# A change to a kernel

A Trainium2 kernel in raw Bass. Each change is traced through the code before it is run; then its result is given, and at the end why.

## The inputs

From the reference program:

~~~python
D_MODEL = 1024
BATCH = 1
SEQ = 512
DEPTH = 2
DEC_BATCH = 1
DEC_SEQ = 32
PAST_LEN = 256
CHUNK = 64
Q_BLOCK = 128
N_MEM = 256
MEM_HEADS = 4
MEM_HEAD = D_MODEL // MEM_HEADS
MEM_SCALE = MEM_HEAD ** -0.5
RG_WIDTH = D_MODEL // 4
RG_BLOCKS = 4
RG_BLOCK = RG_WIDTH // RG_BLOCKS
CONV_W = 4
LRU_C = 8.0
RW_HEADS = 4
RW_HEAD = 64
RW_WIDTH = RW_HEADS * RW_HEAD
RW_DECAY_LORA = 32
RW_A_LORA = 32
RW_G_LORA = 64
RW_IN = 3 * RW_WIDTH + RW_DECAY_LORA + RW_A_LORA + RW_G_LORA
RW_SPLITS = [RW_WIDTH, 2 * RW_WIDTH, 3 * RW_WIDTH, 3 * RW_WIDTH + RW_DECAY_LORA,
             3 * RW_WIDTH + RW_DECAY_LORA + RW_A_LORA]
GN_EPS = 64e-5
L2_EPS = 1e-12
MLA_HEADS = 8
QK_NOPE = 64
QK_ROPE = 32
V_HEAD = 64
Q_LORA = 256
KV_LORA = 128
MLA_IN = Q_LORA + KV_LORA + QK_ROPE
MLA_WIDTH = MLA_HEADS * V_HEAD
MLA_SCALE = (QK_NOPE + QK_ROPE) ** -0.5
ROPE_BASE = 10000.0
MIX_IN = 2 * RG_WIDTH + RW_IN + MLA_IN
MIX_SPLITS = [RG_WIDTH, 2 * RG_WIDTH, 2 * RG_WIDTH + RW_IN]
EPS = 1e-6
~~~

The reference program's inputs, by name, type and shape:

~~~text
x_prompt: float32 [1, 512, 1024]
x_sample: float32 [1, 32, 1024]
state_rg_conv: float32 [2, 1, 3, 256]
state_rg_h: float32 [2, 1, 256]
state_rw_shift: float32 [2, 1, 896]
state_rw_wkv: float32 [2, 1, 4, 64, 64]
cache_mla_ckv: float32 [2, 1, 256, 128]
cache_mla_krope: float32 [2, 1, 256, 32]
cache_mem_k: float32 [2, 1, 256, 4, 256]
cache_mem_v: float32 [2, 1, 256, 4, 256]
mem_prompt: float32 [1, 256, 1024]
norm_mix: float32 [2, 1024]
w_in: float32 [2, 1024, 1824]
rg_conv_w: float32 [2, 4, 256]
rg_conv_b: float32 [2, 256]
rg_wa: float32 [2, 4, 64, 64]
rg_ba: float32 [2, 256]
rg_wx: float32 [2, 4, 64, 64]
rg_bx: float32 [2, 256]
rg_lambda: float32 [2, 256]
rw_mu: float32 [2, 896]
rw_w0: float32 [2, 256]
rw_w2: float32 [2, 32, 256]
rw_a0: float32 [2, 256]
rw_a2: float32 [2, 32, 256]
rw_g2: float32 [2, 64, 256]
rw_k_k: float32 [2, 256]
rw_k_a: float32 [2, 256]
rw_r_k: float32 [2, 4, 64]
rw_gn_w: float32 [2, 256]
rw_gn_b: float32 [2, 256]
mla_q_norm: float32 [2, 256]
mla_kv_norm: float32 [2, 128]
mla_w_uq: float32 [2, 256, 8, 96]
mla_w_uk: float32 [2, 128, 8, 64]
mla_w_uv: float32 [2, 128, 8, 64]
w_out: float32 [2, 1024, 1024]
norm_mem: float32 [2, 1024]
norm_mem_kv: float32 [2, 1024]
mem_w_q: float32 [2, 1024, 4, 256]
mem_w_k: float32 [2, 1024, 4, 256]
mem_w_v: float32 [2, 1024, 4, 256]
mem_w_o: float32 [2, 4, 256, 1024]
norm_ffn: float32 [2, 1024]
ffn_w1: float32 [2, 1024, 4096]
ffn_w2: float32 [2, 4096, 1024]
norm_final: float32 [1024]
~~~

## The kernel

This version passes the check below. Parts that the changes do not touch are left out, as marked.

~~~python
import numpy as np
import concourse.bass as bass
from concourse import mybir
from contextlib import ExitStack
DEPTH, SEQ, DEC, PAST, D = 2, 512, 32, 256, 1024
T = SEQ + DEC
HALF_T = T // 2
KT = D // 128
MEM, MHEADS = 256, 4
RG_COLS, CONV = 2, 4
RGW = (CONV - 1) + SEQ + (CONV - 1) + DEC
XCW = RGW - (CONV - 1)
XH = XCW // 2 + 1
RWT = 7
RWW = 1 + SEQ + 1 + DEC
CH = 64
GRP = 128
NG = SEQ // GRP + 1
FR = SEQ + CH
# ... lines 20 to 24 left out
KEYS = T + PAST
# ... lines 26 to 124 left out
PIECES = [(0, T // 2), (T // 2, T), (0, SEQ), (SEQ, KEYS)]
# ... lines 126 to 157 left out
def _rec_steps():
# ... lines 159 to 170 left out
    for pair in zip(*lanes):
        slots += pair
# ... lines 173 to 185 left out
    return order
TURNS = _turns()
CROSSES = sum(levels_of(g) - 1 for g in range(NG))
PER_LAYER = {
    "sq_ready": 24, "sq_added": 21, "rms_sum": 3, "rms_rstd": 3, "h_hi": 32, "h_ready": 32,
    "f_raw": 8, "f_mixed": 8, "f_hi": 8, "f_ready": 8, "f_mixed_hi": 4, "f_mixed_ready": 4,
    "comb": 4 * SEVENS, "f_a1": SEVENS, "f_u2": SEVENS, "f_u3": SEVENS, "f_c11": SEVENS, "f_c22": SEVENS,
    "f_c21": SEVENS, "f_c12": SEVENS,
    "frames_zeroed": 1, "rows_kept": 2,
    "rg_conv": 1, "rg_z": 4, "rg_a": 2, "rg_scan": 1, "rg_gates": 1, "rg_gelu_in": 1, "rg_gelu": 1, "rg_ix": 1, "rg_ln": 1, "rg_q": 1,
    "rg_sq": 1, "rg_done": 1,
    "low_ready": 1, "low_tanh": 1, "low_z": 4, "low_gate": 4, "kk_raw": 1, "kk_sq": 1, "kk_sum": 2,
    "kk_rstd": 1, "rk_ready": 1, "rk_sum": 2, "bonus": 2,
    "decay_cum": 2, "decay_exp": 2, "factors": 1,
    "tok_T": NG, "tok_out": NG, "score_l": NG, "score_l_out": NG, "score_m": NG, "score_m_out": NG,
    "cross": CROSSES, "cross_out": CROSSES, "merge": CROSSES + NG, "merge_out": CROSSES + NG,
    "mv": NG, "mv_out": NG, "solve": NG, "solve_out": NG, "blocks": NG, "blocks_out": NG,
# ... lines 203 to 212 left out
def build(nc, wall, lw_d, vec_d, cst_d, x_d, mem_d, mks_d, mvs_d, outs):
# ... lines 214 to 218 left out
    with ctx:
        base = nc.sbuf_base + -nc.sbuf_base % 32
        def place(name, col, shape, dtype):
            return nc.alloc_sbuf_tensor_at(name, shape, dtype, offset=base + 4 * col)
# ... lines 223 to 225 left out
        col = {}
        def carve(at, limit, **shapes):
            got = []
            for name, shape in shapes.items():
                col[name] = at
                got.append(place(name, at, (128,) + shape, F32)[(slice(None),) * (len(shape) + 1)])
                at += int(np.prod(shape))
                at += -at % 8
            assert at - 7 <= limit, (at, limit)
            col["end"] = at
            return got
        xT, hT, ring, lw, vec, derv, cst, rs, stat, last_rows, mrs = carve(
            0, ARENA, xT=(8, T), hT=(8, T), ring=(RING, 8, 128), lw=(NLW,), vec=(DEPTH, NV), derv=(DEPTH, 12),
            cst=(NCST,), rs=(T,), stat=(64,), last_rows=(30,), mrs=(MEM,))
        FIX = col["end"]
        hL = place("hL", col["hT"], [128, 8, T], F32R)
# ... lines 242 to 244 left out
        MIX = FIX + 8 * T + HALVES * 1024
        xs, kk, cq, ckv, kr, rg, gate, raw, ell, bneg, aq, ak, aP, aPT = carve(
            MIX, ARENA, xs=(RWT, FR), kk=(2, FR), cq=(2, T), ckv=(T,), kr=(T,), rg=(2, RGW), gate=(2, T),
            raw=(RWT, RWW), ell=(2, FR), bneg=(2, FR), aq=(2, T), ak=(2, KEYS), aP=(2, 512), aPT=(2, 512))
        ringR = place("ringR", col["ring"], [128, RING, 1024], F32R)
        lwL = place("lwL", col["lw"], [128, NLW], F32R)
        cqL = place("cqL", col["cq"], [128, 2, T], F32R)
        aqH = place("aqH", col["aq"], [128, 2, T], F32R)
        aqL = place("aqL", col["hT"], [128, 2, T], F32R)
        akH = place("akH", col["ak"], [128, 2, KEYS], F32R)
        akL1 = place("akL1", col["xs"], [128, KEYS], F32R)
        aPTf, = carve(col["aPT"], ARENA, aPTf=(1024,))
        odd_turned, = carve(col["kk"] + 512, col["cq"], odd_turned=(384,))
        k_prompt, = carve(col["xs"] + 2 * FR, col["kk"], k_prompt=(SEQ,))
        k_others, = carve(col["rg"] + 792, col["gate"] + 64, k_others=(KEYS - SEQ,))
        av, = carve(col["raw"] - 1024, col["ell"] - 2 * T, av=(7, 512))
        bonus, = carve(col["ell"] - 2 * T, col["ell"], bonus=(2, T))
        ra, rix, ru, e1, et = carve(col["aq"], ARENA - 1096, ra=(2, XCW), rix=(2, XCW), ru=(2, XCW), e1=(2, T),
                                    et=(T,))
        gx, lat_sq, lat_r, e2 = carve(col["aq"], ARENA - 1096, gx=(2, T), lat_sq=(3, T), lat_r=(2, T), e2=(2, T))
        xc, = carve(ARENA - 1096, ARENA, xc=(2, XCW))
        rh = rgo = xc[:, :, 0:T]
        afr, bf, be = carve(FIX, MIX, afr=(2, 2, FR), bf=(2, FR), be=(2, FR))
        SIDE = HALVES * 512
        KF = [col["end"], FIX + 8 * T + SIDE + 448]
        kf = place("kf", KF[0], [128, 2, KF[1] - KF[0]], F32)[:, :, 0:FR]
        P0, = carve(KF[0] + FR, MIX, P=(4, CH))
        KE = [col["end"], KF[1] + FR]
        ke = place("ke", KE[0], [128, 2, KE[1] - KE[0]], F32)[:, :, 0:FR]
        assert KF[0] >= FIX + 8 * T and KF[0] + FR <= FIX + 8 * T + 1024 <= KE[0] and KE[0] + FR <= FIX + 8 * T + 2048
        assert KF[1] + FR <= FIX + 8 * T + SIDE + 1024 <= KE[1] and KE[1] + FR <= FIX + 8 * T + SIDE + 2048
        assert all(HALF[l * NU + 12 + i] == 2 * i for l in range(DEPTH) for i in range(3))
# ... lines 277 to 283 stand in the diff
        ctx1 += carve(col["rg"], col["gate"] + 64, TK1=(3, 256), decay=(NCH, 2))
        ctx1 += carve(col["kk"], col["cq"], BK1=(2, 256))
        decay = ctx1.pop(5)
        LG, MG, XX, P, TK, BK = ([a, b] for a, b in zip(ctx0, ctx1))
        yrw = hT[:, 2:4, :]
        mem32, = carve(MIX, ARENA, mem32=(8, MEM))
        msq, = carve(MIX + 8 * MEM, ARENA, msq=(8, MEM))
        memL = place("memL", MIX, [128, 8, MEM], F32R)
        memH = place("memH", MIX + 8 * MEM, [128, 8, MEM], F32R)
        oT, mq, mks, mvs, mkp, mvp, mP, mPT, sq = carve(
            MIX, ARENA, oT=(8, T), mq=(8, T), mks=(8, MEM), mvs=(2, D), mkp=(8, MEM), mvp=(2, D), mP=(3, 256),
            mPT=(2, 2, T), sq=(2, T))
        hb, = carve(MIX, col["sq"], hb=(7, 4, HALF_T))
        hbL = place("hbL", MIX, [128, 7, 4, HALF_T], F32R)
        hbH = place("hbH", MIX + 28 * HALF_T, [128, 7, 4, HALF_T], F32R)
        hid_odd = place("hid_odd", col["lw"] + NLW - 8 * T, [128, 8, T], F32)[:, :, :]
        hidL_odd = place("hidL_odd", col["lw"] + NLW - 8 * T, [128, 8, T], F32R)
        hidH_odd = place("hidH_odd", MIX + 56 * HALF_T, [128, 8, T], F32R)
        assert MIX + 56 * HALF_T + 8 * T <= col["sq"]
# ... lines 303 to 306 left out
        sums, = carve(col["sq"] + 2 * T, ARENA, sums=(2, 512))
        hid, hidL, hidH = (hT, hid_odd), (hL, hidL_odd), (hH, hidH_odd)
        PS = ctx.enter_context(nc.psum_tensor("PS", [128, 8 * 512], F32))
        def C(name, a, b, rows=slice(0, 128)):
            return cst[rows, CST[name] + a:CST[name] + b]
# ... lines 312 to 319 left out
        def pair(ap, n=2):
            return ap.rearrange("p (a b) -> p a b", a=n)
        ident, ones, bones = (C(n, 0, 128) for n in ("ident", "ones", "bones"))
# ... lines 323 to 346 left out
        vstep, astep, setup_abs, setup_exp, setup_vec = (
            sem(n) for n in ("vstep", "astep", "setup_abs", "setup_exp", "setup_vec"))
        s = {n: sem(n) for n in PER_LAYER}
        before = dict(sq_ready=8, sq_added=7, rms_sum=1, rms_rstd=1)
        def at(l, name, i=1):
            return before.get(name, 0) + l * PER_LAYER[name] + i
# ... lines 353 to 450 left out
        def uqH(l, h):
            return pair(ringR[:, slot_of_out(l, h % 2), T:T + 256])
# ... lines 453 to 456 left out
        def norm_sums(l, i, gate=False):
            if i == 0:
                return pair(bank(5))
            n = NORM_PARTS[1][1] - NORM_PARTS[1][0]
            return two_banks(3 if gate else (PARITY[tile_no(l, "out")] + 1) % 2, 0, n)
        def norm_rstd(i):
            a, b = NORM_PARTS[i]
            return ell[:, :, a:b] if i else rstd_early
# ... lines 465 to 508 left out
        def _(e):
            def put(kind, out, src):
                e.dma_start(out, src).then_inc(stored[kind], 16)
            def add_squares(r, first=1, last=7):
                for k in range(first, last + 1):
# ... lines 514 to 516 left out
                    e.tensor_tensor(sq[:, 0, :], sq[:, 0, :], sq[:, 1, :], ALU.add).then_inc(s["sq_added"], 1)
# ... lines 518 to 520 left out
            def combine(l, q, i):
                first, second = load_no(l, "f1", 2 * q), load_no(l, "f1", 2 * q + 1)
                done = lambda p, j: e.wait_ge(w_lo, tile_no(l, "f1", 7 * p + j) + 1)
                if i == 0:
# ... lines 525 to 527 left out
                    e.tensor_tensor(sums[:, 0, :], raw_half(second, 0), raw_half(second, 1), ALU.add)\
                        .then_inc(s["comb"], 1)
                elif i == 1:
# ... lines 531 to 534 left out
                    e.tensor_tensor(sums[:, 1, :], sums[:, 0, :], raw_half(first, 0), ALU.subtract)\
                        .then_inc(s["comb"], 1)
                elif i == 2:
                    e.tensor_tensor(raw_half(second, 0), raw_half(first, 0), raw_half(second, 0), ALU.subtract)\
                        .then_inc(s["comb"], 1)
                else:
                    done(q, M6)
                    e.tensor_tensor(sums[:, 1, :], raw_half(first, 1), sums[:, 1, :], ALU.subtract)\
                        .then_inc(s["comb"], 1)
            e.wait_ge(cst_ld, 16)
            load_small(0)
            e.wait_ge(s["sq_added"], 7)
            for l in range(DEPTH):
                if l:
                    e.wait_ge(pe_done, l * NU)
                    e.wait_ge(stored["last"], 16 * l)
                e.memset(xs[:, :, T:FR], 0.0)
                e.memset(ell[:, :, T:FR], 0.0)
                e.memset(bneg[:, :, T:FR], 0.0)
                e.memset(kk[:, :, T:FR], 0.0)
                e.wait_ge(s["rg_scan"], at(l, "rg_scan"))
                e.tensor_copy(pair(last_rows[:, 26:30]), rh[:, :, SEQ - 1:T:DEC]).then_inc(s["rows_kept"], 1)
# ... lines 557 to 563 stand in the diff
                e.wait_ge(s["rows_kept"], at(l, "rows_kept", 2))
                put("last", outs["last_out"][l], last_rows[:, :])
                e.wait_ge(s["kr_ready"], at(l, "kr_ready"))
                put("latent", outs["kr_out"][l], kr[rope, :])
                e.wait_ge(s["ckv_n"], at(l, "ckv_n"))
                put("latent", outs["ckv_out"][l], ckv)
                e.wait_ge(s["rg_done"], at(l, "rg_done"))
                e.wait_ge(s["frames_zeroed"], at(l, "frames_zeroed"))
                for j in range(2):
                    e.tensor_copy(aqH[chunk_rows, j, :], C("cos", 0, T, chunk_rows))
                    ins = e.tensor_copy(akH[chunk_rows, j, 0:SEQ], C("maskk", 0, SEQ, chunk_rows))
                ins.then_inc(s["marks"], 1)
                e.wait_ge(s["marks"], at(l, "marks"))
                e.wait_ge(s["state_out"], at(l, "state_out", nth("state", NG - 1)))
                put("wkv", outs["wkv_out"][l, :, 1], S[:, 2, :, :])
                e.wait_ge(s["state_out"], at(l, "state_out", NCH))
# ... lines 580 to 583 left out
                if l == 0:
                    e.wait_ge(msq_ready, 1)
                    for k, n in enumerate((4, 2, 1)):
                        if k:
                            e.wait_ge(msq_added, k)
                        e.tensor_tensor(msq[:, 0:n, :], msq[:, 0:n, :], msq[:, n:2 * n, :],
                                        ALU.add).then_inc(msq_added, 1)
# ... lines 591 to 611 left out
        def _(e):
# ... lines 613 to 802 left out
            for l in range(DEPTH):
# ... lines 804 to 985 left out
                def project(n):
# ... lines 987 to 996 left out
                    elif p == 2:
                        mm(o, W("uk", 64 * h, 64 * h + 128), ckv[:, 0:SEQ]).then_inc(s["k_mm"], 1)
# ... lines 999 to 1156 left out
        def _(e):
# ... lines 1158 to 1160 left out
            def link(ins):
                nonlocal steps
                steps += 1
                ins.then_inc(astep, 1)
                e.wait_ge(astep, steps)
# ... lines 1166 to 1209 left out
            for l in range(DEPTH):
# ... lines 1211 to 1217 left out
                for i in range(N_IN):
# ... lines 1219 to 1273 left out
                    elif i == 13:
                        e.wait_ge(s["lat_sum"], at(l, "lat_sum"))
                        act(lat_r[:, 0, :], Q(2), ACT.Ln, scale=1.0 / 256, bias=K(C_EPS))
                        link(act(lat_r[:, 1, :], Q(3), ACT.Ln, scale=1.0 / 128, bias=K(C_EPS)))
# ... lines 1278 to 1283 left out
                def decays():
                    e.wait_ge(s["decay_cum"], at(l, "decay_cum", 1))
                    act(decay.rearrange("p n t -> p t n"),
                        Lc.rearrange("p t (n i) -> p t n i", i=CH)[:, :, :, CH - 1], ACT.Exp, scale=-1.0)
                    act(ke, le, ACT.Exp)
                    wait_tile(e, l, "in", N_IN - 1)
                    act(bf, Lc, ACT.Exp)
                    act(afr[:, 1, :, :], Lc, ACT.Exp, scale=-1.0).then_inc(s["decay_exp"], 1)
                def decays_left():
                    e.wait_ge(s["decay_cum"], at(l, "decay_cum", 2))
                    act(afr[:, 0, :, :], afr[:, 0, :, :], ACT.Exp, scale=-1.0).then_inc(s["decay_exp"], 1)
# ... lines 1295 to 1303 left out
                def tokens_out(g):
                    x, r = lane_of(g), live(g)
                    e.wait_ge(s["tok_T"], at(l, "tok_T", nth("tokens", g)))
                    act(TK[x][r, 0:2, :], pair(bank(2 * x))[r], ACT.Copy)
                    act(BK[x][r], pair(bank(2 * x + 1))[r], ACT.Copy).then_inc(s["tok_out"], 1)
                def merged_out(g, b):
# ... lines 1310 to 1314 left out
                    else:
                        for c in chunks_of(g):
                            last = act(XX[x][rows_of[c], 1, :, :], pair(bank(2 * x + 1, 0, 256), 4)[rows_of[1 - c]],
# ... lines 1318 to 1321 left out
                def solved_out(g):
                    x, r = lane_of(g), live(g)
                    e.wait_ge(s["solve"], at(l, "solve", nth("solve", g)))
                    act(TK[x][r, 1:3, :], pair(bank(2 * x))[r], ACT.Copy).then_inc(s["solve_out"], 1)
# ... lines 1326 to 1334 left out
                def norm_early(i):
# ... lines 1336 to 1338 left out
                    elif i == 2:
                        e.wait_ge(s["gn_var"], at(l, "gn_var"))
                        link(act(rstd_early, rstd_early, ACT.Ln, scale=1.0 / 64, bias=K(C_GN)))
# ... lines 1342 to 1385 left out
                def turned_out(u):
# ... lines 1387 to 1390 left out
                    else:
                        act(turned(u)[0:DEC, 0:DEC], bank(6, 0, DEC)[0:DEC, :], ACT.Copy)
                        last = act(pair(turned(u)[:, DEC:3 * DEC]), pair(bank(6, 128, 384))[:, :, 0:DEC], ACT.Copy)
                    last.then_inc(s["a_T_out"], 1)
                def head_out(u):
                    h, b = UNITS[u]
                    n = 128 if b < 4 else DEC
# ... lines 1398 to 1403 stand in the diff
                    keys_hi(2)
                    queries_hi(1)
                    keys_hi(3)
                    for j in range(1, 5):
                        values_out(j)
# ... lines 1409 to 1413 left out
                    for u, (h, b) in enumerate(UNITS):
                        n, nk = (128, 128 * b + 128) if b < 4 else (DEC, KEYS - SEQ)
# ... lines 1416 to 1436 left out
                        yield
                    turned_out(len(UNITS) - 1)
                    head_out(len(UNITS) - 2)
                    yield
                    head_out(len(UNITS) - 1)
                e.wait_ge(s["rows_kept"], at(l, "rows_kept", 2))
                decays()
                rotary_keys_hi(0)
                e.wait_ge(s["frames_zeroed"], at(l, "frames_zeroed"))
                weave(recurrence(), attention())
                group_norm()
                for i in range(8):
                    ahead(l, "out", i)
                    if l == 0 and i == 1:
                        e.wait_ge(tokens_ld, 16)
                        act(msq[:, :, :], mem32, ACT.Square).then_inc(msq_ready, 1)
                    if l == 0 and i == 4:
                        e.wait_ge(mem_sum, 1)
                        link(act(mrs, bank(6, 0, MEM), ACT.Ln, scale=1.0 / D, bias=K(C_EPS)))
# ... lines 1456 to 1461 left out
                for st in ("mk", "mv"):
                    for i in range(8):
# ... lines 1464 to 1476 left out
                        else:
                            o = values_bank(l, i) * 512
                            act(mvp[:, :, 128 * i - 128:128 * i + 128], pair(PS[:, o:o + 1024])[:, :, 0:256],
# ... lines 1480 to 1493 left out
                def attention_mem():
                    for kind, n in MEM_STEPS:
# ... lines 1496 to 1501 left out
                        elif kind == "turn":
# ... lines 1503 to 1505 left out
                            act(mPT[:, h % 2, :, 128 * b:128 * b + m], pair(bank(6, 0, 256))[:, :, 0:m],
                                ACT.Copy).then_inc(s["m_T_out"], 1)
                        elif kind == "weigh":
                            a, b = ((0, SEQ), (SEQ, T))[n % 2]
# ... lines 1510 to 1515 left out
                def up_raw(k):
                    a = Q11 if k < 4 else Q21
                    act(hb[:, a:a + (T3 - Q11 + 1 if k < 4 else 2):T3 - Q11 if k < 4 else 1, k % 4, :],
                        pair(xT[:, k, :]), ACT.Copy, scale=V(l, "g_ffn", k)).then_inc(s["f_raw"], 1)
# ... lines 1520 to 1579 left out
        def _(e):
            steps = 0
            def link(ins):
                nonlocal steps
                steps += 1
                ins.then_inc(vstep, 1)
                e.wait_ge(vstep, steps)
            tt, stt, ts = e.tensor_tensor, e.scalar_tensor_tensor, e.tensor_scalar
            def split(n):
                e.wait_ge(w_hi, n + 1)
                l, (st, i) = n // NU, UNIT_LIST[n % NU]
                if st == "f1":
                    tt(wL[:, HALF[n], :], up_source(l, i // 7, i % 7), plain(wH[:, HALF[n], :]),
                       ALU.subtract).then_inc(w_lo, 1)
                    return
                whole = [m[:, HALF[n]:HALF[n] + 2, :].rearrange("p a b -> p (a b)") for m in (wH, wL)]
                tt(whole[1], ring[:, load_no(l, st, i) % RING].rearrange("p a b -> p (a b)"), plain(whole[0]),
                   ALU.subtract).then_inc(w_lo, 1)
# ... lines 1598 to 1600 left out
            def scaled_lo(l, h_from, gain, k):
                e.wait_ge(s["h_hi"], at(l, "h_hi", h_from + k + 1))
                stt(hL[:, k, :], xT[:, k, :], V(l, gain, k), plain(hH[:, k, :]), ALU.mult, ALU.subtract)\
                    .then_inc(s["h_ready"], 1)
            def mixed_lo(l, h_from, src, k, j):
                e.wait_ge(s["h_hi"], at(l, "h_hi", h_from + j + 1))
                tt(hL[:, k, :], src[:, k, :], plain(hH[:, k, :]), ALU.subtract).then_inc(s["h_ready"], 1)
# ... lines 1608 to 1610 left out
            def residual(l, st, i):
# ... lines 1612 to 1615 left out
                tt(xT[:, k, :], ps, xT[:, k, :], ALU.add).then_inc(evac["dve"], 1)
# ... lines 1617 to 1620 left out
            four = lambda a: pair(stat[:, a:a + 4])
            stt(four(4), lam, -1.0, lam, ALU.mult, ALU.max).then_inc(setup_abs, 1)
            link(ts(four(24), lam, -1.0, 0.0, ALU.mult, ALU.max))
# ... lines 1624 to 1627 left out
            for k in range(1, 8):
# ... lines 1629 to 1631 left out
                tt(sq[:, 0, :], sq[:, 0, :], oT[:, k, :], ALU.add).then_inc(s["sq_added"], 1)
            e.wait_ge(setup_exp, 1)
            link(ts(four(28), four(0), 2.0, None, ALU.add))
            link(e.reciprocal(four(32), four(28)))
            link(tt(four(28), four(0), four(32), ALU.mult))
            link(tt(four(32), four(28), four(28), ALU.mult))
            link(ts(four(36), four(32), 1.0 / 15, None, ALU.mult))
            for k in (13, 11, 9, 7, 5, 3):
                link(stt(four(36), four(36), 1.0 / k, four(32), ALU.add, ALU.mult))
            link(stt(four(36), four(36), 1.0, four(28), ALU.add, ALU.mult))
            link(stt(four(36), four(36), 2.0, four(24), ALU.mult, ALU.add))
# ... lines 1643 to 1646 left out
            for l in range(DEPTH):
                if l:
                    e.wait_ge(stored["mem"], 32 * l)
                e.memset(raw[:, :, 0:1], 0.0)
                e.tensor_copy(raw[:, :, SEQ + 1], vec[:, l, VEC["shift"]:VEC["shift"] + 7])
                e.memset(rg[:, :, 0:3], 0.0)
                link(e.tensor_copy(rg[:, :, 3 + SEQ:6 + SEQ], pair(vec[:, l, VEC["conv_s"]:VEC["conv_s"] + 6])))
                def uq_lo(h):
                    e.wait_ge(s["uq_hi"], at(l, "uq_hi", h + 1))
                    tt(uq(lwL, h), uq(lw, h), plain(uqH(l, h)), ALU.subtract).then_inc(s["uq_lo"], 1)
                for i, name in enumerate(IN):
# ... lines 1658 to 1662 left out
                    elif i == 14:
                        for k in range(2):
                            e.wait_ge(s["cq_hi"], at(l, "cq_hi", k + 1))
                            ins = tt(cqL[:, k, :], cq[:, k, :], plain(cqH(l, k)), ALU.subtract)
                        ins.then_inc(s["cq_lo"], 1)
                        by_chunk = lambda m: m.rearrange("p t (n i) -> p t n i", i=CH)
                        end = by_chunk(Lc)[:, :, :, CH - 1:CH].to_broadcast([128, 2, NCH, CH])
                        tt(by_chunk(le), by_chunk(Lc), end, ALU.subtract).then_inc(s["decay_cum"], 1)
                    ps = take_tile(l, "in", i)
                    t = int(name[-1]) if name[-1].isdigit() else 0
                    if name[0] == "x":
                        tt(raw[:, t, 1:1 + SEQ], ps[:, 0:SEQ], rs[:, 0:SEQ], ALU.mult)
                        tt(raw[:, t, 2 + SEQ:RWW], ps[:, SEQ:T], rs[:, SEQ:T], ALU.mult).then_inc(evac["dve"], 1)
                        wait_evac(e, l, "in", i)
                        tt(xs[:, t, 0:SEQ], raw[:, t, 0:SEQ], raw[:, t, 1:1 + SEQ], ALU.subtract)
                        link(tt(xs[:, t, SEQ:T], raw[:, t, 1 + SEQ:RWW - 1], raw[:, t, 2 + SEQ:RWW], ALU.subtract))
                        stt(xs[:, t, 0:SEQ], xs[:, t, 0:SEQ], V(l, "mu", t), raw[:, t, 1:1 + SEQ], ALU.mult, ALU.add)
                        ins = stt(xs[:, t, SEQ:T], xs[:, t, SEQ:T], V(l, "mu", t), raw[:, t, 2 + SEQ:RWW],
                                  ALU.mult, ALU.add)
                        if t == 6:
                            ins.then_inc(s["low_ready"], 1)
                        else:
                            link(ins)
                        if t in (2, 3):
                            ins = ts(kk[:, t - 2, 0:T], xs[:, t, 0:T], V(l, "k_k", t - 2), None, ALU.mult)
                            if t == 3:
                                ins.then_inc(s["kk_raw"], 1)
# ... lines 1690 to 1693 left out
                    elif name == "kr":
                        tt(kr[rope, :], ps[rope, :], C("cos", 0, T, rope), ALU.mult)
                        tt(aq[rope, 0, :], ps[swap, :], C("sin", 0, T, swap), ALU.mult).then_inc(evac["dve"], 1)
                        wait_evac(e, l, "in", i)
                        link(tt(kr[rope, :], kr[rope, :], aq[rope, 0, :], ALU.add))
# ... lines 1699 to 1701 left out
                    else:
                        tt(rg[:, t, 3:3 + SEQ], ps[:, 0:SEQ], rs[:, 0:SEQ], ALU.mult)
                        tt(rg[:, t, 6 + SEQ:RGW], ps[:, SEQ:T], rs[:, SEQ:T], ALU.mult).then_inc(evac["dve"], 1)
                        wait_evac(e, l, "in", i)
                        link(ts(xc[:, t, :], rg[:, t, 0:XCW], V(l, "conv_w", t), V(l, "conv_b", t),
                                ALU.mult, ALU.add))
                        for j in range(1, CONV):
                            ins = stt(xc[:, t, :], rg[:, t, j:j + XCW], V(l, "conv_w", 2 * j + t), xc[:, t, :],
                                      ALU.mult, ALU.add)
                            if j < CONV - 1 or t == 0:
                                link(ins)
                        if t:
                            ins.then_inc(s["rg_conv"], 1)
                    if i == 3:
                        e.wait_ge(s["low_gate"], at(l, "low_gate", 2))
                        ts(ell[:, :, 0:T], ell[:, :, 0:T], 0.5 * EXP_HALF, 0.5 * EXP_HALF, ALU.mult, ALU.add)
                    elif i == 5:
                        e.wait_ge(s["low_gate"], at(l, "low_gate", 4))
                        link(ts(bneg[:, :, 0:T], bneg[:, :, 0:T], 0.5, 0.5, ALU.mult, ALU.add))
                        ts(xs[64:128, 6, 0:T], xs[64:128, 6, 0:T], 0.5, 0.5, ALU.mult, ALU.add)
# ... lines 1722 to 1727 stand in the diff
                        for t in range(2):
                            link(ts(et, bneg[:, t, 0:T], -1.0, V(l, "k_a", t), ALU.add, ALU.mult))
                            link(stt(xs[:, 2 + t, 0:T], et, 1.0, xs[:, 2 + t, 0:T], ALU.add, ALU.mult))
                    elif i == 8:
                        e.wait_ge(s["kk_rstd"], at(l, "kk_rstd"))
                        link(tt(kk[:, :, 0:T], kk[:, :, 0:T], e1, ALU.mult))
                        link(stt(bneg[:, :, 0:T], kk[:, :, 0:T], -1.0, bneg[:, :, 0:T], ALU.mult, ALU.mult))
                        e.wait_ge(s["rg_sq"], at(l, "rg_sq"))
                        link(stt(rix, ru, 0.5, rix, ALU.mult, ALU.mult))
                    elif i == 9:
                        for t in range(2):
                            e.tensor_tensor_scan(rh[:, t, 0:SEQ], ra[:, t, 0:SEQ], rix[:, t, 0:SEQ], 0.0, ALU.mult,
                                                 ALU.add)
                            ins = e.tensor_tensor_scan(rh[:, t, SEQ:T], ra[:, t, SEQ + 3:XCW], rix[:, t, SEQ + 3:XCW],
                                                       V(l, "h0", t), ALU.mult, ALU.add)
                        ins.then_inc(s["rg_scan"], 1)
                        e.wait_ge(s["rg_scan"], at(l, "rg_scan"))
                        link(tt(gx, gate, gate, ALU.mult))
                    elif i == 10:
                        link(ts(gx, gx, 0.044715, 1.0, ALU.mult, ALU.add))
                        tt(gx, gx, gate, ALU.mult).then_inc(s["rg_gelu_in"], 1)
                    elif i == 11:
                        e.wait_ge(s["rg_gelu"], at(l, "rg_gelu"))
                        link(stt(gate, gx, 1.0, gate, ALU.add, ALU.mult))
                        e.wait_ge(s["rows_kept"], at(l, "rows_kept", 1))
                        stt(rgo, gate, 0.5, rh, ALU.mult, ALU.mult).then_inc(s["rg_done"], 1)
                    elif i == 12:
                        for t in range(2):
# ... lines 1756 to 1765 stand in the diff
                            ins = stt(cq[:, t, :], cq[:, t, :], V(l, "q_norm", t), lat_r[:, 0, :], ALU.mult, ALU.mult)
                        ins.then_inc(s["cq_n"], 1)
                    elif i == 13:
                        e.wait_ge(s["rows_kept"], at(l, "rows_kept", 2))
                        for t in range(2):
                            e.wait_ge(s["rk_sum"], at(l, "rk_sum", t + 1))
                            tt(bonus[:, t, :], Q(2 + t), xs[:, 4 + t, 0:T], ALU.mult).then_inc(s["bonus"], 1)
                e.wait_ge(s["frames_zeroed"], at(l, "frames_zeroed"))
                def factors_of_keys():
# ... lines 1775 to 1781 stand in the diff
                        tt(bf, bneg, bf, ALU.mult)
                    elif i == 3:
                        tt(afr[:, 1, :, :], xs[:, 0:2, :], afr[:, 1, :, :], ALU.mult)
                    else:
                        e.wait_ge(s["decay_exp"], at(l, "decay_exp", 2))
                        tt(afr[:, 0, :, :], kk, afr[:, 0, :, :], ALU.mult).then_inc(s["factors"], 1)
                def score_l_out(g):
                    x, r = lane_of(g), live(g)
                    e.wait_ge(s["score_l"], at(l, "score_l", nth("score_l", g)))
                    tt(pair(LG[x].rearrange("p a n -> p (a n)"))[r], two_banks(x, 0, 256, r),
                       bc(C("mask2", 0, 256, r), 2)[:, :, :], ALU.mult)
                    q = far(g)
                    tt(pair(P[x].rearrange("p a n -> p (a n)"))[q], two_banks(x, 256, 384, q),
                       bc(C("lev", 0, 128, q), 2), ALU.mult).then_inc(s["score_l_out"], 1)
                def score_m_out(g):
                    x, r = lane_of(g), live(g)
                    e.wait_ge(s["score_m"], at(l, "score_m", nth("score_m", g)))
                    tt(pair(MG[x].rearrange("p a n -> p (a n)"))[r], two_banks(x, 0, 256, r),
                       bc(C("mask2", 0, 256, r), 2), ALU.mult).then_inc(s["score_m_out"], 1)
                def cross_out(g, b):
                    x, r = lane_of(g), far(g)
                    e.wait_ge(s["cross"], at(l, "cross", nth("cross", g, b)))
                    tt(P[x][r], pair(crossed(x), 4)[r], bc(C("lev", CH * b + CH, CH * b + 2 * CH, r), 4),
                       ALU.mult).then_inc(s["cross_out"], 1)
                def diagonals(g):
# ... lines 1807 to 1810 left out
                    link(tt(P[x][:, 0:2 * n, :], bc(C("id64", 0, CH), 2 * n),
                            d.unsqueeze(2).to_broadcast([128, 2 * n, CH]), ALU.mult))
                def blocks_out(g):
# ... lines 1814 to 1816 left out
                    tt(XX[x][:, 0, 0:2 * n, :].rearrange("p (c t) n -> p c (t n)", t=2), two_banks(x, 0, 128)[:, 0:n, :],
                       P[x][:, 0:2 * n, :].rearrange("p (c t) n -> p c (t n)", t=2), ALU.add)
                    for c in chunks_of(g):
                        ins = tt(rp[:, c, :, :], pair(bank(2 * x + c, 256, 384)), afr[:, 1, :, frames(g, c)], ALU.add)
                    ins.then_inc(s["blocks_out"], 1)
                def states_out(g, c):
# ... lines 1823 to 1825 left out
                    e.tensor_copy(S[:, 2 if n == NCH - 1 else (n + 1) % 2, :, :], pair(bank(2 * x + c, 128, 256))).then_inc(s["state_out"], 1)
                    e.tensor_copy(yrw[:, :, CH * n:CH * n + m], pair(bank(2 * x + c, 384, 512))[:, :, 0:m])\
# ... lines 1828 to 1846 left out
                def norm_mean(i):
                    y = yrw[:, :, slice(*NORM_PARTS[i])]
                    e.wait_ge(s["gn_sum"], at(l, "gn_sum", 2 * i + 1))
                    stt(y, norm_sums(l, i), -1.0 / 64, y, ALU.mult, ALU.add).then_inc(s["gn_mean"], 1)
                def norm_gated(i):
# ... lines 1852 to 1854 left out
                    for t in range(2):
                        gated = norm_sums(l, i, True)[:, t, :]
                        stt(yrw[:, t, cols], yrw[:, t, cols], V(l, "gn_w", t), gated, ALU.mult, ALU.mult)
                        ins = stt(bonus[:, t, cols], bonus[:, t, cols], V(l, "gn_b", t), gated, ALU.add, ALU.mult)
                    ins.then_inc(s["gn_gated"], 1)
                    e.wait_ge(s["gn_gated"], at(l, "gn_gated", i + 1))
                def norm_end(i):
                    y = yrw[:, :, slice(*NORM_PARTS[i])]
                    e.wait_ge(s["gn_rstd"], at(l, "gn_rstd", i + 1))
                    link(tt(y, y, norm_rstd(i), ALU.mult))
                    tt(y, y, bonus[:, :, slice(*NORM_PARTS[i])], ALU.add).then_inc(s["rw_y"], 1)
# ... lines 1866 to 1877 left out
                def queries_out(n):
# ... lines 1879 to 1885 left out
                    tt(q[0:QKD, :], ps[0:QKD, :], C("cos", a, b, slice(0, QKD)), ALU.mult)
                    tt(rs[rope, a:b], ps[swap, :], C("sin", a, b, swap), ALU.mult).then_inc(s["q_read"], 1)
                    e.wait_ge(s["q_read"], at(l, "q_read", i))
                    tt(q[rope, :], q[rope, :], rs[rope, a:b], ALU.add).then_inc(s["q_sum"], 1)
                def queries_lo(n):
# ... lines 1891 to 1893 left out
                    tt(aqL[0:QKD, h % 2, a:b], hT[0:QKD, h % 2, a:b], plain(aqH[0:QKD, h % 2, a:b]),
                       ALU.subtract).then_inc(s["q_out"], 1)
                def rotary_keys_lo(j):
                    tt(akL(l, j)[rope, 0:T], kr[rope, :], plain(akH[rope, j, 0:T]), ALU.subtract)
                    tt(akL(l, j)[rope, T:KEYS], W("kr", 0, PAST, rope), plain(akH[rope, j, T:KEYS]), ALU.subtract)
                def keys_lo(n):
# ... lines 1900 to 1907 left out
                    tt(akL(l, h % 2)[0:64, a:b], whole, plain(akH[0:64, h % 2, a:b]),
                       ALU.subtract).then_inc(s["k_out"], 1)
                def maximum(u, name, n, nk, scale, scores):
                    e.wait_ge(s[name + "_score"], at(l, name + "_score", u + 1))
                    link(e.reduce_max(stat[0:n, 16 + u % 2:17 + u % 2], bank(scores, 0, nk)[0:n, :], AX))
                    ts(stat[0:n, 18 + u % 2:19 + u % 2], stat[0:n, 16 + u % 2:17 + u % 2], -scale, None,
                       ALU.mult).then_inc(s[name + "_max"], 1)
                def normalise(u, name, p, n, nk):
                    e.wait_ge(s[name + "_exp"], at(l, name + "_exp", u + 1))
                    r = stat[0:n, 22 + u % 2:23 + u % 2]
                    link(e.reciprocal(r, stat[0:n, 20 + u % 2:21 + u % 2]))
                    m = p[0:n, u % 2, 0:nk]
                    ts(m, m, r, None, ALU.mult).then_inc(s[name + "_norm"], 1)
# ... lines 1921 to 1926 stand in the diff
                    queries_out(1)
                    keys_lo(2)
                    queries_lo(0)
# ... lines 1930 to 1936 stand in the diff
                        maximum(u, "a", *size(b), MLA_SCALE, bank_of(("s", u)))
                        yield
                        if u == NORM_UNITS[0]:
                            norm_mean(0)
                        elif u == NORM_UNITS[2]:
# ... lines 1942 to 1960 left out
                for i in range(8):
                    ahead(l, "out", i)
                    if i == 4:
                        e.wait_ge(mem_rstd, 1)
                        e.wait_ge(tokens_ld, 16 * (l + 1))
                        for k in range(8):
                            ins = stt(mem32[:, k, :], mem32[:, k, :], V(l, "g_memkv", k), mrs, ALU.mult, ALU.mult)
                        ins.then_inc(s["mem_scaled"], 1)
                    if i == 6:
                        e.wait_ge(s["mem_hi"], at(l, "mem_hi"))
                        tt(memL[:, :, :], mem32, plain(memH[:, :, :]), ALU.subtract).then_inc(s["memn"], 1)
# ... lines 1972 to 2001 left out
                def up_lo(k):
                    e.wait_ge(s["f_hi"], at(l, "f_hi", k + 1))
                    if k >= 4:
                        two = [p[:, Q21:Q22 + 1, k - 4, :] for p in (hbL, hb, hbH)]
                        tt(two[0], two[1], plain(two[2]), ALU.subtract).then_inc(s["f_ready"], 1)
                        return
                    tt(q12L[:, k, :], hb[:, T3, k, :], plain(q12H[:, k, :]), ALU.subtract)
                    e.wait_ge(s["f_mixed"], at(l, "f_mixed", k + 1))
                    tt(hbL[:, Q11, k, :], hb[:, Q11, k, :], plain(hbH[:, Q11, k, :]), ALU.subtract)\
                        .then_inc(s["f_ready"], 1)
                def mixed_up_lo(n):
                    e.wait_ge(s["f_mixed_hi"], at(l, "f_mixed_hi", n + 1))
                    b = (T1, T2, T3, T4)[n]
                    tt(hbL[:, b, :, :], hb[:, b, :, :], plain(hbH[:, b, :, :]), ALU.subtract)\
                        .then_inc(s["f_mixed_ready"], 1)
                for i in range(8):
# ... lines 2018 to 2021 left out
                    if i < 4:
                        tt(x[:, T1, :], x[:, T3, :], x[:, Q11, :], ALU.subtract).then_inc(s["f_mixed"], 1)
                    else:
                        e.wait_ge(s["f_mixed"], at(l, "f_mixed", i - 3))
                        link(tt(x[:, T2, :], x[:, Q22, :], x[:, T1, :], ALU.subtract))
                        tt(x[:, T3, :], x[:, Q22, :], x[:, T3, :], ALU.subtract)
                        tt(x[:, T4, :], x[:, Q21, :], x[:, T2, :], ALU.subtract).then_inc(s["f_mixed"], 1)
                        e.wait_ge(s["f_mixed"], at(l, "f_mixed", i + 1))
                    up_lo(i)
                def hid_lo(n):
# ... lines 2032 to 2034 left out
                    tt(hidL[g][:, k, :], hid[g][:, k, :], plain(hidH[g][:, k, :]), ALU.subtract)\
                        .then_inc(s["hid_lo"], 1)
                for st, i in FFN:
# ... lines 2038 to 2049 left out
                    elif st == "f1":
                        q, j = i // 7, i % 7
                        if j == M2:
                            wait_tile(e, l, "f1", i)
                            e.wait_ge(s["f_a1"], at(l, "f_a1", q - PLAIN + 1))
                            tt(hid_part(q, 0, 0), up_bank(l, q, 2), hid_part(q, 0, 0), ALU.add).then_inc(s["f_c11"], 1)
                        elif j == M7:
                            e.wait_ge(s["f_u3"], at(l, "f_u3", q - PLAIN + 1))
                            tt(hid_part(q, 1, 1), up_bank(l, q, 1), hid_part(q, 1, 1), ALU.add).then_inc(s["f_c22"], 1)
# ... lines 2059 to 2065 left out
                        elif j == M3:
                            wait_tile(e, l, "f1", i)
                            tt(hid_part(q, 0, 1), up_bank(l, q, 1), hid_part(q, 0, 1), ALU.add).then_inc(s["f_c12"], 1)
# ... lines 2069 to 2083 left out
            for k in range(8):
                stt(hT[:, k, :], xT[:, k, :], C("g_final", k, k + 1), rs, ALU.mult, ALU.mult).then_inc(y_ready, 1)
# ... lines 2086 to 2090 left out
def _constants(norm_final):
# ... lines 2092 to 2096 left out
    row, col = i[:, None], i[None, :]
# ... lines 2098 to 2123 left out
def kernel(**inputs):
# ... lines 2125 to 2138 left out
    def put(name, at, m, r=slice(0, 128)):
# ... lines 2140 to 2192 left out
    ins = [nc.dram_tensor(k, v.shape, F32, kind="ExternalInput").ap() for k, v in arrays.items()]
# ... lines 2194 to 2213 left out
~~~

## The check

Each version is built for the chip and then run in the instruction-level simulator with its race detector on. The run must end, and the outputs must be finite and agree with the reference within bounds. A version can fail by a data race, a semaphore race, a deadlock, NaN or inf, wrong values, a read of memory that it has not written, or a refusal by the build. The simulator fills memory that was never written with NaN and refuses most reads of bytes that still belong to an earlier tile.

## Change 1, to the kernel above

~~~diff
--- before.py
+++ after.py
@@ -277,7 +277,8 @@
         TK0, BK0, LG0 = carve(KE[0] + FR, KF[1], TK=(3, 256), BK=(2, 256), LG=(4, 128))
         MG0, XX0, S = carve(KE[1] + FR, MIX, MG=(4, 128), XX=(2, 4, CH), S=(3, 2, CH))
         ctx0 = [LG0, MG0, XX0, P0, TK0, BK0]
-        Lc, le = kf, ke
+        Lc, = carve(col["raw"], col["raw"] + 4 * RWW, Lc=(2, FR))
+        le = ke
         one = dict(LG=(4, 128), MG=(4, 128), XX=(2, 4, CH), P=(4, CH))
         ctx1 = carve(col["ell"], col["aq"], **{n + "1": v for n, v in one.items()})
         rstd_early, = carve(col["end"], col["aq"], rstd_early=(2, 2 * GRP))
@@ -557,7 +558,7 @@
                 for c, a in ((0, SEQ), (3, RGW - 3)):
                     e.tensor_copy(pair(last_rows[:, 14:26])[:, :, c:c + 3], rg[:, :, a:a + 3])
                 wait_evac(e, l, "in", IN.index("x5"))
-                e.tensor_copy(pair(last_rows[:, 0:14], 7), raw[:, :, SEQ:RWW:RWW - 1 - SEQ])\
+                e.tensor_copy(pair(last_rows[:, 8:14], 3), raw[:, 4:7, SEQ:RWW:RWW - 1 - SEQ])\
                     .then_inc(s["rows_kept"], 1)
                 wait_evac(e, l, "in", N_IN - 1)
                 e.memset(S[:, 0, :, :], 0.0).then_inc(s["frames_zeroed"], 1)
@@ -1398,6 +1399,7 @@
                     e.wait_ge(s["a_pv"], at(l, "a_pv", weighed_no(u)))
                     act(hT[:, 4 + h // 2, 128 * b:128 * b + n], weighed(n), ACT.Copy).then_inc(s["a_o"], 1)
                 def attention():
+                    e.wait_ge(s["decay_cum"], at(l, "decay_cum", 2))
                     values_out(0)
                     queries_hi(0)
                     yield
@@ -1722,6 +1724,9 @@
                     elif i == 6:
                         e.wait_ge(s["rg_gates"], at(l, "rg_gates"))
                         stt(rix, rix, 1.0, xc, ALU.add, ALU.mult).then_inc(s["rg_ix"], 1)
+                        link(e.tensor_copy(pair(last_rows[:, 0:8], 4), raw[:, 0:4, SEQ:RWW:RWW - 1 - SEQ]))
+                        for t in range(2):
+                            e.tensor_tensor_scan(Lc[:, t, :], C("reset", 0, FR), ell[:, t, :], 0.0, ALU.mult, ALU.add)
                     elif i == 7:
                         e.wait_ge(s["rg_ln"], at(l, "rg_ln"))
                         tt(ru, ru, xc, ALU.subtract).then_inc(s["rg_q"], 1)
@@ -1756,10 +1761,6 @@
                             ins = stt(e2[:, t, :], xs[:, t, 0:T], V(l, "r_k", t), xs[:, 2 + t, 0:T],
                                       ALU.mult, ALU.mult)
                         ins.then_inc(s["rk_ready"], 1)
-                        for t in range(2):
-                            ins = e.tensor_tensor_scan(Lc[:, t, :], C("reset", 0, FR), ell[:, t, :], 0.0, ALU.mult,
-                                                       ALU.add)
-                        link(ins)
                         e.wait_ge(s["lat_rstd"], at(l, "lat_rstd"))
                         stt(ckv, ckv, V(l, "kv_norm"), lat_r[:, 1, :], ALU.mult, ALU.mult).then_inc(s["ckv_n"], 1)
                         for t in range(2):
@@ -1775,7 +1776,6 @@
                     e.wait_ge(s["decay_exp"], at(l, "decay_exp", 1))
                     tt(be, bneg, ke, ALU.mult)
                     tt(ke, xs[:, 2:4, :], ke, ALU.mult)
-                    e.wait_ge(s["decay_cum"], at(l, "decay_cum", 2))
                     tt(kf, xs[:, 2:4, :], bf, ALU.mult)
                 def factors(i):
                     if i == 2:
@@ -1921,6 +1921,7 @@
                 def size(b):
                     return (128, 128 * b + 128) if b < 4 else (DEC, KEYS - SEQ)
                 def attention():
+                    tt(afr[:, 0, :, :], Lc, ell, ALU.subtract).then_inc(s["decay_cum"], 1)
                     e.wait_ge(s["kr_ready"], at(l, "kr_ready"))
                     queries_out(0)
                     yield
@@ -1930,7 +1931,6 @@
                     rotary_keys_lo(0)
                     queries_lo(1)
                     keys_lo(3)
-                    tt(afr[:, 0, :, :], Lc, ell, ALU.subtract).then_inc(s["decay_cum"], 1)
                     factors_of_keys()
                     yield
                     for u, (h, b) in enumerate(UNITS):
~~~

### Trace

1. Hunks in order.
- `Lc` leaves `kf` for the start of `raw`: (2, 576), 1152 columns, limit `4 * RWW` = 2184.
- Gpsimd's second kept-rows copy shrinks from tiles 0..6 to tiles 4..6.
- ACT's `attention()` gains a wait for `decay_cum` 2 before `values_out(0)`.
- Vector at `i == 6` gains a copy of `raw[:, 0:4]` rows into `last_rows[:, 0:8]` and the two scans `ell` -> `Lc`.
- Vector at `i == 12` loses the two scans and their link.
- `factors_of_keys` loses its `decay_cum` 2 wait.
- `tt(afr[:, 0], Lc, ell)` moves to the start of Vector's `attention()`.

2. Space. FR = 512+64 = 576, so `Lc` occupies raw+0..raw+1151 of 2184 allowed. With RWW = 546 it covers raw tiles 0, 1 and the first 60 columns of tile 2. `bonus` starts at ell-1088, near raw+2736, and is clear of it. `av` runs raw-1024..raw+2560 and covers `Lc`.

3. Can ACT's `values_out` overwrite `Lc` before its last read? The last reader is `tt(afr[:, 0, :, :], Lc, ell, ...)`, which increments `decay_cum` to 2. ACT now waits for that value before `values_out(0)`. Its own reads in `decays()` precede this on ACT. The Vector increment stands before any `kr_ready` or query wait in `attention()`, and ACT's `decays()` needs only `decay_cum` 1 from `i == 14`. No cycle shows here, though the weave bodies are partly left out.

4. Does removing the wait in `factors_of_keys` expose `kf`? It protected `Lc` when that was `kf`. `kf` is now distinct from `Lc`, and ACT's read of `Lc` is covered by `decay_exp` 1. `tt(kf, ...)` overwrites nothing that still holds the cumulative decays.

5. Are raw tiles 0..3 finished at `i == 6`? The order `IN` is left out. The code requires `rg_gates` at 6 and uses `xs[:, 2 + t]` around 7, but the positions of x0 and x1 do not show. This remains undecided.

6. The moved scan reads `ell[:, t, :]`, all 576 columns. Who writes them? Columns 0..543 come from the low gate and the Vector `ts` at `i == 3`, with the `low_gate` waits and later links between. Columns 544..575 come only from Gpsimd: `e.memset(ell[:, :, T:FR], 0.0)`. That is another engine, so a semaphore is required.

7. What orders that memset before the scan? Gpsimd issues memsets of `xs`, `ell`, `bneg` and `kk` with no increment, then `e.wait_ge(s["rg_scan"], at(l, "rg_scan"))`, and only then the copy that raises `rows_kept` to 1. `rg_scan` is incremented by Vector at `i == 9`. The first Gpsimd signal after the memsets therefore cannot exist until Vector has passed `i == 9`. In layer 0, `rows_kept` is 0 at `i == 6`; in layer 1 it is 2 and the new values 3 and 4 are still to come.

8. Before the change the scans stood at `i == 12`, behind the Vector line at `i == 11`: `e.wait_ge(s["rows_kept"], at(l, "rows_kept", 1))`. That wait carried the memset too. At `i == 6` it is five tiles in the future. Could another route help? The waits at or before 6 are on PE tiles, `low_gate` and `rg_gates`, from PE and ACT. Neither can have learned of the memset, because Gpsimd has posted nothing since it. `frames_zeroed` comes after `rows_kept` 2 in Gpsimd's order. The Trainium skill's architecture page says that engines synchronise only through semaphores, so the read of 32 columns per tile is unordered with the write. In layer 0 the bytes could even be unwritten, but Gpsimd starts its memsets early and would normally win in time.

9. A second place: `last_rows[:, 0:8]` is now written by Vector. In layer 0, Gpsimd's `put("last", ...)` follows `rg_scan`, hence follows the linked copy. In layer 1 the copy overwrites bytes that layer 0's DMA reads. Gpsimd waits on `stored["last"]` at 16, but signals nothing before Vector's `i == 6`; Vector's printed wait is for `stored["mem"]`. This is possibly unordered as well, subject to lines left out.

10. Forecast: the earliest and firmest fault is the scan at `i == 6` in layer 0 against Gpsimd's memset of `ell[:, :, T:FR]`. It is unordered on every schedule, since Gpsimd's next signal needs a later Vector instruction. The values would likely be correct by timing, so the race detector should be what reports it. The `last_rows` overlap ranks second, the unseen order of `IN` third.

Verdict before the run: it fails with a data race (chance of passing: 6 in 100).

### Result

The version failed with a data race.

~~~text
RaceCondition: Single-core race (core 0)
READ(ell_72) without proper synchronization with prior op WRITE(ell_72) which is Pool instruction #8, but this READ is only synchronized with Pool instructions through #4.
Prior Instruction I-684 :  PL Memset out=[dt.float32@ell_72_set+544:[[1152, 128], [576, 2], [1, 32]]] mode=Const constant=0 
Current Instruction I-20004 : DVE TensorScalarPtr wait:S[vstep]>=33 out=[dt.float32@Lc_113_set:[[1152, 128], [1, 576]]] in=[dt.float32@cst_55_set+2240:[[3336, 128], [1, 576]], 0, dt.float32@ell_72_set:[[1152, 128], [1, 576]]] op0=AluOpType.mult reverse0=False op1=AluOpType.add reverse1=False apply_transpose=False is_tensor_scalar_addr=False is_scalar_tensor_tensor=True is_tensor_tensor_scan=True negate_second_output=False 
~~~

## Trying a fix

Steps 6 to 8 found this. `READ(ell_72)` is Vector's moved scan I-20004, and Pool instruction #8 is I-684, the memset at offset 544. The scan knows Pool only through #4. Vector can zero its own tails. For step 9's layer 1 overwrite of `last_rows`, possibly unordered, Vector also gets a wait for `stored["last"]`.

~~~diff
--- before.py
+++ after.py
@@ -551,5 +551,4 @@
                     e.wait_ge(stored["last"], 16 * l)
                 e.memset(xs[:, :, T:FR], 0.0)
-                e.memset(ell[:, :, T:FR], 0.0)
                 e.memset(bneg[:, :, T:FR], 0.0)
                 e.memset(kk[:, :, T:FR], 0.0)
@@ -1650,4 +1649,5 @@
                 if l:
                     e.wait_ge(stored["mem"], 32 * l)
+                    e.wait_ge(stored["last"], 16 * l)
                 e.memset(raw[:, :, 0:1], 0.0)
                 e.tensor_copy(raw[:, :, SEQ + 1], vec[:, l, VEC["shift"]:VEC["shift"] + 7])
@@ -1725,4 +1725,5 @@
                         e.wait_ge(s["rg_gates"], at(l, "rg_gates"))
                         stt(rix, rix, 1.0, xc, ALU.add, ALU.mult).then_inc(s["rg_ix"], 1)
+                        e.memset(ell[:, :, T:FR], 0.0)
                         link(e.tensor_copy(pair(last_rows[:, 0:8], 4), raw[:, 0:4, SEQ:RWW:RWW - 1 - SEQ]))
                         for t in range(2):
~~~

The memset now precedes the linked copy on Vector, so the copy's `vstep` wait covers it before either scan reads `ell`. In layer 1 the wait for `stored["last"]` at 16 orders the copy after the store, which Pool issued in layer 0, so no cycle arises. No semaphore or space is added. What remains open is whether `IN` finishes x0 to x3 by 6, and whether the left-out weave steps tolerate the new `decay_cum` wait on ACT. Chance of passing: 77 in 100.

The patched version failed with a data race.

~~~text
RaceCondition: Single-core race (core 0)
WRITE(av_89) without proper synchronization with prior op READ(Lc_113) which is Activation instruction #71, but this WRITE is only synchronized with Activation instructions through #65.
Prior Instruction I-16808 : ACT Activation out=[dt.float32@afr_101_set+1152:[[2304, 128], [1, 1152]]] in=[dt.float32@Lc_113_set:[[1152, 128], [1, 1152]], 0, -1, 0] func=ActivationFunctionType.Exp  update:S[decay_exp]++1
Current Instruction I-16814 : ACT Activation wait:S[v_mm]>=1 out=[dt.float32@av_89_set+1024:[[3584, 128], [1, 512]]] in=[dt.float32@PS_set+3072:[[4096, 128], [1, 512]], 0, 1, 0] func=ActivationFunctionType.Copy  update:S[v_out]++1
~~~

### A second try, on top of the first

The `ell_72` race no longer shows; another fault that it hid does. I-16814 is `values_out(0)` on ACT, writing `av_89` from column 512 to 1023 of its float32 elements at offset 1024, that is `ell` storage's neighbour `raw`, columns 0 to 511. I-16808 is the last line of `decays()`, which reads all 1152 columns of `Lc_113` from the same start. Both run on ACT, whose later write knows ACT only through #65, while the read is #71. Step 3 took program order on ACT as enough. The wait for `decay_cum` 2 follows Vector's read alone, since Vector has not yet waited for `decay_exp`. Moving `Lc` under `av` set this off. A repair must show ACT that its read has ended, and `decay_exp` 1 says exactly that.

~~~diff
--- before.py
+++ after.py
@@ -1290,4 +1290,5 @@
                     act(bf, Lc, ACT.Exp)
                     act(afr[:, 1, :, :], Lc, ACT.Exp, scale=-1.0).then_inc(s["decay_exp"], 1)
+                    e.wait_ge(s["decay_exp"], at(l, "decay_exp", 1))
                 def decays_left():
                     e.wait_ge(s["decay_cum"], at(l, "decay_cum", 2))
~~~

ACT waits at the end of `decays()` for the increment of its own last `Lc` read, so every `values_out` write comes after it. The instruction stands before the wait, so it cannot deadlock, and `decays_left` raises the count only after the wait. Vector's removed wait for `decay_cum` 2 also guarded `ell` against `LG1`, but its wait for `decay_exp` 2 carries that. The left-out weave steps remain the main risk. Chance of passing: 80 in 100.

The patched version passed the check.

The run confirms that both reported races are gone; nothing was run on a chip. The patch cures them and keeps the move. Vector now zeroes the `ell` tail, and ACT waits for its last exponential before `rotary_keys_hi(0)`. The second try's remark on `LG1` rests on left-out recurrence steps: that the wait for `decay_exp` 2 comes before the first write to `LG1` is not printed. No run tested the `stored["last"]` wait alone. The second try's "from column 512 to 1023 of its float32 elements" is false: the write covers `av` elements 1024 to 1535.

## Why change 1 failed

The rule for the first fault comes from the message and the Trainium skill's architecture overview: engines synchronise only through semaphores, and unsynchronised access is a real hazard. In the original kernel, Vector's `rows_kept` 1 wait at `i == 11` ordered the memset before the scans at `i == 12`. Nothing orders the pair on a chip either. The early memset would likely land first; not run.

The second fault's rule comes from the second message: the race detector does not take ACT's program order as proof that an earlier read has ended before a later write to the same bytes. ACT needs a wait that follows the completion of that read. `decay_cum` 2 rests on ACT's earlier work at most, not on its `Lc` read. Before the change `Lc` lay in `kf`, outside `av`, so `values_out` wrote other bytes. Whether a chip could let that later ACT write pass the read was not run.

The trace in hindsight. The forecast was right. Steps 6 to 8 decided it: columns 544 to 575, no increment on the memset, and the lost cover of the `i == 11` wait. The second race, inside ACT, was not in step 10's ranking.

Step 8 is false in "The waits at or before 6 are on PE tiles, `low_gate` and `rg_gates`": Vector also waits on `vstep`, on its own evacuations and, in layer 1, on `stored["mem"]`. None of these is a Pool compute signal.

Step 3 is false in "ACT's `decays()` needs only `decay_cum` 1": the printed body also has `wait_tile(e, l, "in", N_IN - 1)`, and an ACT wait for `rows_kept` 2 stands before the call. Its "Its own reads in `decays()` precede this on ACT" is true as program order, but the check asked for completion as well, and step 3 missed that. Step 3 also has no ground for "The last reader is `tt(afr[:, 0, :, :], Lc, ell, ...)`": no printed line orders that Vector read after ACT's exponentials of `Lc`, and the read in the second message is one of these.

Step 5 left `IN` undecided; the patched version keeps the copy and scans at `i == 6` and passes, so that doubt likely closes. Step 9's overlap on `last_rows` rested in part on left-out lines. No run reported it, and the patched version orders it with a Vector wait.

To carry over. When a read is moved earlier on one engine, list every writer of its full range, padding columns included, and check that each writer's signal can be raised before the new place; a wait passed over by the move may have ordered a write whose name it does not bear. When a buffer moves, check its new neighbours for reads and later writes on the same engine too, since program order alone may not satisfy the check.
